# A change to a kernel

A Trainium2 kernel in Tile. Each change is traced through the code before it is run; then its result is given, and at the end why.

## The inputs

From the reference program:

~~~python
D_MODEL = 1024
BATCH = 1
SEQ = 512
DEPTH = 1
CHUNK = 64
Q_BLOCK = 128
EPS = 1e-6
DN_HEADS = 8
DN_DK = 128
DN_DV = 128
DN_CONV = 4
MLA_HEADS = 8
MLA_NOPE = 128
MLA_ROPE = 64
MLA_DV = 128
MLA_KV_RANK = 256
ROPE_THETA = 10000.0
D_FF = 2816
FFN_CONV = 3
DN_QK = DN_HEADS * DN_DK
DN_V = DN_HEADS * DN_DV
MLA_QD = MLA_HEADS * (MLA_NOPE + MLA_ROPE)
MLA_VD = MLA_HEADS * MLA_DV
IN_SPLITS = (DN_QK, DN_QK, DN_V, DN_V, DN_HEADS, DN_HEADS, MLA_QD, MLA_KV_RANK, MLA_ROPE, D_MODEL, D_MODEL)
D_IN = DN_QK * 2 + DN_V * 2 + DN_HEADS * 2 + MLA_QD + MLA_KV_RANK + MLA_ROPE + 2 * D_MODEL
PLE_DIM = 256
BRANCH_WIDTH = D_MODEL // 2
N_BRANCH = 4
SG_BLOCK = 128
SG_GROUPS = 4
SG_WIDTH = BRANCH_WIDTH
GLA_HEADS = 4
GLA_DK = 64
GLA_DV = BRANCH_WIDTH // GLA_HEADS
GLA_RANK = 16
GLA_TAU = 16.0
ATT_HEADS = 8
ATT_HD = BRANCH_WIDTH // ATT_HEADS
ATT_BAND = 9
MAX_REL = 256
REL_TABLE = CHUNK + MAX_REL
CONV_WIDTH = BRANCH_WIDTH
CONV_K = 31
D_FF_2 = 4 * D_MODEL
def setup_inputs(seed=0):
    out = dict(first_inputs(seed))
    for name, value in second_inputs(seed + 1).items():
        if name != "x":
            out[name + "_2"] = value
    return out
def setup_inputs(seed=0):
    import zlib
    import numpy as np
    out = dict(_drawn_inputs(seed))
    spreads = {}
    factors = {'norm1_w': 8.0,
     'dn_norm_w': 8.0,
     'mla_kv_norm_w': 8.0,
     'mla_w_uk': 3.143,
     'mla_q_norm_w': 8.0,
     'mla_k_norm_w': 8.0,
     'norm2_w': 7.398,
     'ffn_conv_b': 26.603,
     'sg_ln_g_2': 35.832,
     'sg_ln_b_2': 64.0,
     'gla_b_a_2': 16.563,
     'gla_norm_g_2': 31.984,
     'conv_dw_b_2': 70.896,
     'conv_ln_g_2': 200.0,
     'conv_ln_b_2': 200.0,
     'b_gate_2': 51.735,
     'norm3_g_2': 200.0,
     'b_ple_gate_2': 200.0,
     'norm1_g_2': 5.079,
     'sg_b_2': 25.296,
     'gla_w_a2_2': 4.927,
     'att_rel_bias_2': 31.533,
     'norm2_g_2': 8.0,
     'p_2': 8.0,
     'w_ple_gate_2': 8.0,
     'w_ple_2': 8.0}
    for name, (base, spread) in spreads.items():
        noise = np.random.default_rng([zlib.crc32(name.encode()), seed]).standard_normal(out[name].shape)
        drawn = base * np.exp(spread * noise) if base else spread * noise
        out[name] = __import__('jax').numpy.asarray(drawn.astype(out[name].dtype))
    for name, factor in factors.items():
        out[name] = (out[name] * factor).astype(out[name].dtype)
    return out
~~~

## The kernel

This version passes the check below. Parts that the changes do not touch are left out, as marked.

~~~python
from contextlib import ExitStack
import numpy as np
import concourse.bass as bass
import concourse.tile as tile
from concourse import mybir
F32 = mybir.dt.float32
F32R = mybir.dt.float32r
I32 = mybir.dt.int32
AF = mybir.ActivationFunctionType
ALU = mybir.AluOpType
AX = mybir.AxisListType
P = 128
T = 512
D = 1024
KD = 8
EPS = 1e-6
NEG = -1e30
VECS = [
    ("c", 8), ("b_ada", 48), ("norm1_w", 8), ("dn_conv", 96), ("dn_dt", 4), ("dn_alog", 4),
# ... lines 20 to 24 left out
VO = {}
# ... lines 26 to 30 left out
CONSTS = [
    ("ident", 128), ("ones", 128), ("cst", 4), ("inv", 1), ("sgn", 1),
# ... lines 33 to 37 left out
CO = {}
_o = 0
for _n, _c in CONSTS:
    CO[_n] = (_o, _c)
    _o += _c
NCST = _o
_o = 0
for _n, _c in DCONSTS:
    CO[_n] = (_o, _c)
# ... lines 47 to 52 stand in the diff
def constants():
    out = np.zeros((P, NCST), np.float32)
    outd = np.zeros((P, NDCST), np.float32)
    def put(name, a):
        o, n = CO[name]
        (outd if name in DNAMES else out)[:, o:o + n] = a
    j = np.arange(P)
    i64 = np.arange(64)
    half = j // 64
    put("ident", np.eye(P))
    put("ones", 1.0)
    put("bdones", half[:, None] == half[None, :])
    put("onesA", (half == 0)[:, None] * np.ones((1, P)))
    put("onesB", (half == 1)[:, None] * np.ones((1, P)))
# ... lines 67 to 76 left out
    put("eye16", np.eye(16).reshape(1, 256))
# ... lines 78 to 86 left out
def wtiles(w):
    k, n = w.shape
    return np.ascontiguousarray(w.reshape(k // P, P, n // P, P).transpose(2, 1, 0, 3))
def cols(v):
    return v.reshape(-1, P).T
def layout(i):
    a = {}
    a["xT"] = np.ascontiguousarray(i["x"][0].T.reshape(KD, P, T).transpose(1, 0, 2))
    a["pT"] = np.ascontiguousarray(i["p_2"][0, 0].T.reshape(2, P, T).transpose(1, 0, 2))
    a["pos"] = np.ascontiguousarray(i["positions"])
    a["consts"], a["dconsts"] = constants()
# ... lines 98 to 102 left out
    def halves(v):
        v = v.reshape(4, 2)
        return np.concatenate([np.broadcast_to(v[:, 0][None], (64, 4)), np.broadcast_to(v[:, 1][None], (64, 4))])
    parts = {
        "c": cols(i["c"][0]), "b_ada": cols(i["b_ada"][0]), "norm1_w": cols(i["norm1_w"][0]),
        "dn_conv": i["dn_conv_w"][0].reshape(4, 24, P).transpose(2, 1, 0).reshape(P, 96),
# ... lines 109 to 111 left out
        "qr": rope2(qn), "qrs": rope2s(qn), "kr": rope2(kn), "krs": rope2s(kn),
        "fcw": i["ffn_conv_w"][0].reshape(3, 22, P).transpose(2, 1, 0).reshape(P, 66),
        "fcb": cols(i["ffn_conv_b"][0]),
        "n1g": cols(i["norm1_g_2"][0]), "n2g": cols(i["norm2_g_2"][0]), "n3g": cols(i["norm3_g_2"][0]),
        "fg": cols(i["final_g_2"]), "bg": cols(i["b_gate_2"][0].reshape(-1)),
        "bple": cols(i["b_ple_gate_2"][0]),
        "cdw": i["conv_dw_w_2"][0].reshape(31, 4, P).transpose(2, 1, 0).reshape(P, 124),
        "cdb": cols(i["conv_dw_b_2"][0]), "clg": cols(i["conv_ln_g_2"][0]), "clb": cols(i["conv_ln_b_2"][0]),
        "gng": cols(i["gla_norm_g_2"][0]), "gba": cols(i["gla_b_a_2"][0]),
# ... lines 121 to 127 stand in the diff
    o = np.cumsum([0, 1024, 1024, 1024, 1024, 8, 8, 1536, 256, 64, 1024, 1024])
    q3 = w[:, o[6]:o[7]].reshape(D, 8, 192)
    a["w_dn"] = wtiles(w[:, :4096])
    a["w_misc"] = np.ascontiguousarray(
        np.concatenate([w[:, o[8]:o[9]], w[:, o[4]:o[6]]], axis=1).reshape(KD, P, 80).transpose(1, 0, 2))
    a["w_qn"] = wtiles(q3[:, :, :128].reshape(D, 1024))
    a["w_qr"] = wtiles(q3[:, :, 128:].reshape(D, 512))
    a["w_ckv"] = wtiles(w[:, o[7]:o[8]])
    a["w_gdn"] = wtiles(w[:, o[9]:o[10]])
    a["w_gml"] = wtiles(w[:, o[10]:o[11]])
    a["w_uk"] = wtiles(i["mla_w_uk"][0])
    a["w_uv"] = np.ascontiguousarray(i["mla_w_uv"][0].reshape(2, P, 4, 256).transpose(2, 1, 0, 3))
    for n in ("w_out_dn", "w_out_mla", "w_o"):
        a[n] = wtiles(i[n][0])
    a["ffn_up"] = wtiles(i["ffn_w_up"][0])
    a["ffn_down"] = wtiles(i["ffn_w_down"][0])
    w = i["w_in_2"][0]
    o = np.cumsum([0, 512, 512, 256, 256, 512, 512, 16, 512, 512, 512, 512, 512])
    def tok(m):
        return np.ascontiguousarray(m.reshape(KD, P, 2, 256).transpose(2, 1, 0, 3))
    for n, k in (("w_su", 0), ("w_gq", 2), ("w_gk", 3), ("w_gr", 5), ("w_aq", 7), ("w_ak", 8), ("w_ca", 10),
                 ("w_cg", 11)):
        a[n] = wtiles(w[:, o[k]:o[k + 1]])
    for n, k in (("w_sv", 1), ("w_gv", 4), ("w_av", 9)):
        a[n] = tok(w[:, o[k]:o[k + 1]])
    a["w_ga"] = np.ascontiguousarray(w[:, o[6]:o[7]].reshape(KD, P, 16).transpose(1, 0, 2))
    a["w_a2"] = np.ascontiguousarray(i["gla_w_a2_2"][0])
    a["sg_g"] = np.ascontiguousarray(i["sg_ln_g_2"])
    a["sg_bb"] = np.ascontiguousarray(i["sg_ln_b_2"])
    a["sg_w"] = np.ascontiguousarray(i["sg_w_2"][0].transpose(2, 0, 1))
    a["sg_b"] = np.ascontiguousarray(i["sg_b_2"][0].reshape(1, 512))
    r = i["att_rel_bias_2"][0]
    a["relp"] = np.ascontiguousarray(np.pad(r, ((0, 0), (64, 256)), mode="edge")[:, ::-1])
    a["w_br"] = np.stack([wtiles(i["w_branch_2"][0, n]) for n in range(4)])
    a["w_ga4"] = np.stack([wtiles(i["w_gate_2"][0, n]) for n in range(4)])
    a["w_out2"] = wtiles(i["w_out_2"][0])
    a["w_ff1"] = wtiles(i["w_ff1_2"][0])
    a["w_ff2"] = wtiles(i["w_ff2_2"][0])
    a["w_pg"] = wtiles(i["w_ple_gate_2"][0])
    a["w_ple"] = wtiles(i["w_ple_2"][0])
# ... lines 168 to 177 left out
def body(tc, A):
    with ExitStack() as ctx:
        _body(ctx, tc, A)
def _body(ctx, tc, A):
    nc = tc.nc
    PS = bass.MemoryType.PSUM
    def pool(name, bufs=1, space=None, side="left"):
        if space is None:
            return tc.tile_pool(name=name, bufs=bufs, side=side, reuse_waits="tile")
        return tc.tile_pool(name=name, bufs=bufs, space=space, reuse_waits="tile")
    const = ctx.enter_context(pool("const"))
    CS = const.tile([P, NCST], F32, name="CS")
    VS = const.tile([P, NV], F32, name="VS")
    mod = const.tile([P, 48], F32, name="mod")
    s1 = const.tile([P, KD], F32, name="s1")
    s2 = const.tile([P, KD], F32, name="s2")
    krraw = const.tile([64, T], F32, name="krraw")
    CH = 1024
    DC = [None]
    SP = [None]
    def C(name, i=0, n=None):
        o, m = CO[name]
        t = DC[0] if name in DNAMES else CS
        return t[:, o + i:o + (m if n is None else i + n)]
    def V(name, i=0, n=1):
        o, _ = VO[name]
        return VS[:, o + i:o + i + n]
    eps = C("cst", 0, 1)
    table = [None]
    before, group = [], []
    def after(i, others):
        for o in others:
            tc.add_manual_dep(i.ins, o.ins.name,
                              mybir.DependencyInfo(mybir.DependencyClass.NoSync, mybir.DependencyReason.DATA),
                              reason="table set order")
    def actf(func, **kw):
        if func not in (AF.Ln, AF.Exp):
            i = nc.scalar.activation(func=func, **kw)
            after(i, group)
            before.append(i)
            table[0] = None
            return i
        if table[0] is None:
            table[0] = tc.keep_in_program_order(nc.scalar.preload_act_table_set("natural_log_exp_and_others"))
            after(table[0], before)
            before.clear()
            group.clear()
        i = nc.scalar.activation(func=func, **kw)
        after(i, [table[0]])
        group.append(i)
        return i
    def acts(func, **kw):
        i = nc.scalar.activation(func=func, **kw)
        before.append(i)
        table[0] = None
        return i
    def rsqrt(pl, src, n, scale, bias):
# ... lines 235 to 237 left out
        nc.vector.tensor_scalar(out=a, in0=src, scalar1=scale, scalar2=bias, op0=ALU.mult, op1=ALU.add)
# ... lines 239 to 241 left out
        for _ in range(3):
            nc.vector.scalar_tensor_tensor(out=t, in0=y, scalar=-0.5, in1=y, op0=ALU.mult, op1=ALU.mult)
            nc.vector.tensor_tensor(out=t, in0=t, in1=a, op=ALU.mult)
            nc.vector.scalar_tensor_tensor(out=y, in0=t, scalar=1.5, in1=y, op0=ALU.add, op1=ALU.mult)
        return a, y
    def split_by(src, s, hi, lo):
        nc.scalar.activation(out=hi, in_=src, func=AF.Copy, scale=s)
        nc.vector.scalar_tensor_tensor(out=lo, in0=src, scalar=s, in1=hi.bitcast(F32), op0=ALU.mult, op1=ALU.subtract)
    def split(src, hi, lo):
        nc.scalar.activation(out=hi, in_=src, func=AF.Copy)
# ... lines 252 to 262 stand in the diff
        nc.sync.dma_start(out=raw[:, :m].rearrange("p (k c) -> p k c", k=kt), in_=src)
        split(raw[:, :m], hi[:, :m], lo[:, :m])
        return (hi[:, :m].rearrange("p (k c) -> p k c", k=kt), lo[:, :m].rearrange("p (k c) -> p k c", k=kt))
    def mm3(ps, wh, wl, xh, xl, start, stop):
        nc.tensor.matmul(ps, wh, xh, start=start, stop=False)
        nc.tensor.matmul(ps, wh, xl, start=False, stop=False)
        nc.tensor.matmul(ps, wl, xh, start=False, stop=stop)
    PSM = [None]
    def proj(w, xs, kt=KD, m=P, k0=0, ps=None, start=True, stop=True):
        xh, xl = xs
        wh, wl = w if isinstance(w, tuple) else wload(w, kt, m)
        if ps is None:
            ps = PSM[0].tile([P, T], F32, tag="mm", name="mm")
# ... lines 276 to 280 left out
    def ada_steps(pl):
        cb = pl.tile([P, D], F32, name="cb")
        nc.sync.dma_start(out=cb, in_=A["crow"].to_broadcast([P, D]))
        acts(func=AF.Silu, out=cb, in_=cb)
        def one(j):
            if j % 4 == 0:
                st["am"] = pl.tile([P, 4, 2], F32, tag="am", name="am", bufs=2)
            for jj in (j, j + 1):
                for q in range(2):
                    raw = pl.tile([P, T], F32, tag="adraw", name="adraw", bufs=2)
                    qs = slice(q * T, q * T + T)
                    nc.sync.dma_start(out=raw, in_=A["w_adaT"][12 + jj][:, qs])
                    nc.vector.tensor_tensor_reduce(out=raw, in0=raw, in1=cb[:, qs], scale=1.0, scalar=0.0,
                                                   op0=ALU.mult, op1=ALU.add, accum_out=st["am"][:, jj % 4, q:q + 1])
            if j % 4 == 2:
                o = mod[:, 14 + j:18 + j]
                nc.vector.tensor_tensor(out=o, in0=st["am"][:, :, 0], in1=st["am"][:, :, 1], op=ALU.add)
                nc.vector.tensor_tensor(out=o, in0=o, in1=V("b_ada", 14 + j, 4), op=ALU.add)
        st = {}
        return [lambda j=j: one(j) for j in range(0, 32, 2)]
    def rms_rstd(pl, pst, src, kt, n, eps_ap):
        ps = pst.tile([P, T], F32, tag="st", name="stps")
        acc = None
        for k in range(kt):
            sq = pl.tile([P, T], F32, tag="sq", name="sq", bufs=2)
            nc.scalar.activation(out=sq, in_=src(k), func=AF.Square)
            if k == 0:
                acc = sq
            elif k == 1:
                a2 = pl.tile([P, T], F32, tag="sqa", name="sqa", bufs=1)
                nc.vector.tensor_tensor(out=a2, in0=acc, in1=sq, op=ALU.add)
                acc = a2
            else:
                nc.vector.tensor_tensor(out=acc, in0=acc, in1=sq, op=ALU.add)
        nc.tensor.matmul(ps, C("ones"), acc, start=True, stop=True)
        r = pl.tile([P, T], F32, tag="rstd", name="rstd")
        actf(AF.Ln, out=r, in_=ps, scale=1.0 / n, bias=eps_ap)
        actf(AF.Exp, out=r, in_=r, scale=-0.5)
        return r
    SP[0] = ctx.enter_context(pool("stream", 3))
    actx = ExitStack()
    psx = ExitStack()
    PSM[0] = psx.enter_context(pool("psm", 2, PS))
    hp_ = actx.enter_context(pool("hp"))
# ... lines 325 to 414 stand in the diff
    eglA, eglB = small("eglA"), small("eglB")
    al, t1, t2 = small("al"), small("t1"), small("t2")
    ea = dB.tile([P, 4], F32, name="ea")
    bc4 = [P, 8, 4]
    mab = dA.tile([80, T], F32, tag="cacc", name="mab", bufs=2)
    def misc():
        mps = PS0.pop("misc")
        nc.scalar.activation(out=krraw, in_=mps[0:64], func=AF.Copy)
        nc.scalar.activation(out=mab[64:80], in_=mps[64:80], func=AF.Copy)
    def ab():
        aps = ppre.tile([P, T], F32, tag="pre", name="aps")
        selap = C("sel")
# ... lines 427 to 431 left out
        acts(func=AF.Tanh, out=beta, in_=apv[:, :, 4:8], scale=0.5)
        nc.vector.tensor_scalar(out=beta, in0=beta, scalar1=0.5, scalar2=0.5, op0=ALU.mult, op1=ALU.add)
        nc.vector.tensor_tensor(out=al, in0=apv[:, :, 0:4], in1=V("dn_dt", 0, 4).unsqueeze(1).to_broadcast(bc4),
                                op=ALU.add)
        actf(AF.Exp, out=ea, in_=V("dn_alog", 0, 4))
        nc.scalar.activation(out=t1, in_=al, func=AF.Abs)
        actf(AF.Exp, out=t1, in_=t1, scale=-1.0)
        actf(AF.Ln, out=t1, in_=t1, bias=C("cst", 1, 1))
# ... lines 440 to 443 left out
    def decay():
        gps = ppre.tile([P, T], F32, tag="pre", name="gps")
        Gf = G.rearrange("p c e -> p (c e)")
        for n, lh in enumerate(("trit", "bdones", "onesA", "onesB")):
            nc.tensor.matmul(gps[:, n * 32:n * 32 + 32], C(lh), Gf, start=True, stop=True)
# ... lines 449 to 451 left out
        actf(AF.Exp, out=egc, in_=gc)
        nc.vector.tensor_tensor(out=t1, in0=gv(1), in1=gc, op=ALU.subtract)
        actf(AF.Exp, out=kds, in_=t1)
        actf(AF.Exp, out=eglA, in_=gv(2))
        actf(AF.Exp, out=eglB, in_=gv(3))
    tri_b = C("tri").unsqueeze(1).to_broadcast([P, 8, 64])
    trin_b = C("trin").unsqueeze(1).to_broadcast([P, 8, 64])
# ... lines 459 to 461 left out
    Cl16 = dA.tile([P, 4, P], F32, name="Cl16")
    Cl32 = dA.tile([P, 4, P], F32, name="Cl32")
    nc.gpsimd.memset(Cl16, 0.0)
    nc.gpsimd.memset(Cl32, 0.0)
    ST = [dict() for _ in range(4)]
    bc = [P, 8, 64]
    def conv_silu(widx, dst):
        ps = PS0.pop(widx) if widx in PS0 else proj(A["w_dn"][widx], H)
        acc = dA.tile([P, T], F32, tag="cacc", name="cacc", bufs=2)
        nc.scalar.activation(out=acc, in_=ps, func=AF.Copy, scale=V("dn_conv", widx * 4 + 3))
        for s in range(1, 4):
            nc.vector.scalar_tensor_tensor(out=acc[:, s:], in0=ps[:, :T - s], scalar=V("dn_conv", widx * 4 + 3 - s),
                                           in1=acc[:, s:], op0=ALU.mult, op1=ALU.add)
        acts(func=AF.Silu, out=dst, in_=acc.rearrange("p (c t) -> p c t", t=64))
    def proj_steps(p):
        st = ST[p]
        def one(kind, h):
            if "KQ" not in st:
                st["KQ"] = kqp.tile([P, 8, 4, 64], F32, tag="KQ", name="KQ")
            if kind == 2 and "vf" not in st:
                st["vf"] = dA.tile([P, 8, 2, 64], F32, tag="vf", name="vf", bufs=2)
            if kind == 0:
                conv_silu(8 + 2 * p + h, st["KQ"][:, :, h])
            elif kind == 1:
# ... lines 486 to 489 left out
    def z_steps(p):
        st = ST[p]
        def one(h):
            zs = dB.tile([P, T], F32, tag=f"zs{h}", name=f"zs{h}")
            zps = proj(A["w_dn"][24 + 2 * p + h], H)
            acts(func=AF.Silu, out=zs, in_=zps)
            st[f"zs{h}"] = zs
        return [lambda h=h: one(h) for h in range(2)]
    def pre_steps(p):
        st = ST[p]
        def sums():
            ssp = pst.tile([P, T], F32, tag="st", name="ssp")
            for s in range(4):
                kind, h = divmod(s, 2)
                sq = dA.tile([P, 8, 64], F32, tag="dsq", name="dsq", bufs=2)
                nc.scalar.activation(out=sq, in_=st["KQ"][:, :, s], func=AF.Square)
                for c in range(8):
                    nc.tensor.matmul(ssp[64 * h:64 * h + 64, kind * 8 + c:kind * 8 + c + 1], sq[:, c],
                                     C("ones", 0, 1), start=True, stop=True)
# ... lines 509 to 522 left out
        def estep():
            GT = dA.tile([P, 8, 64], F32, tag="dsq", name="GT", bufs=2)
            nc.vector.tensor_tensor(out=GT, in0=tri_b, in1=G[:, :, p].unsqueeze(2).to_broadcast(bc), op=ALU.mult)
            gb = pst.tile([P, T], F32, tag="st", name="gb")
# ... lines 527 to 533 left out
            st["C"] = dA.tile([P, 8, 64], F32, tag="C", name="C")
            st["kd"], st["ut"], st["wt"], st["U"], st["X"], st["kp"], st["vt"] = [], [], [], [], [], [], []
        def kkstep(b):
            KQ, E, Cc = st["KQ"], st["E"], st["C"]
            kk = ppre.tile([P, 4, P], F32, tag="pre", name="kk")
# ... lines 539 to 558 left out
            tp = ppre.tile([P, 4, P], F32, tag="pre", name="tpk")
# ... lines 560 to 570 left out
            tp = ppre.tile([P, 4, P], F32, tag="pre", name="tpv")
# ... lines 572 to 614 left out
            pp = ppre.tile([P, 4, P], F32, tag="pre", name="pp")
# ... lines 616 to 618 left out
        def lvl_steps(b):
# ... lines 620 to 632 left out
                t["P"] = dA.tile([P, 4, P], F32, tag="Pb", name="Pb")
                pp = bdmm(Cl16, st["X"][b])
                nc.scalar.activation(out=t["P"], in_=pp, func=AF.Copy)
            def s1():
# ... lines 637 to 644 left out
                t["P"] = dA.tile([P, 4, P], F32, tag="Pb", name="Pb2")
# ... lines 646 to 665 left out
    def chain_steps(p):
        st = ST[p]
        def state(c):
            b, c4 = divmod(c, 4)
            if c == 0:
                st["o"] = dB.tile([P, 8, P], F32, tag="o", name="o")
                st["ss"] = dB.tile([P, 8], F32, tag="os", name="os", bufs=2)
                st["vn"] = st["ut"][0][:, 0]
                return
            S = st["S"]
# ... lines 676 to 686 left out
        def update(c):
            b, c4 = divmod(c, 4)
            o, vn, S = st["o"], st["vn"], st.get("S")
            if c < 7:
                Sn = dB.tile([P, 2, P], F32, tag="S", name="S", bufs=2)
                for h in range(2):
                    ss = psS.tile([P, P], F32, tag="S", name="ss")
                    nc.tensor.matmul(ss, st["kd"][b][64 * h:64 * h + 64, c4], vn[64 * h:64 * h + 64],
                                     start=True, stop=True)
                    if c == 0:
                        nc.vector.tensor_copy(out=Sn[:, h], in_=ss)
                    else:
                        egl = (eglA, eglB)[h]
                        nc.vector.scalar_tensor_tensor(out=Sn[:, h], in0=S[:, h], scalar=egl[:, c, p:p + 1],
                                                       in1=ss, op0=ALU.mult, op1=ALU.add)
# ... lines 702 to 704 left out
            nc.scalar.activation(out=o[:, c], in_=pc[:, 0], func=AF.Copy, scale=st["rq"][:, c:c + 1])
# ... lines 706 to 709 left out
            nc.scalar.activation(out=junk, in_=o[:, c], func=AF.Square, accum_out=st["ss"][:, c:c + 1])
        def post():
            o, os = st["o"], st["ss"]
            _, r = rsqrt(dB, os, 8, 1.0 / 128, EPS)
            nc.vector.tensor_tensor(out=o, in0=o, in1=r.unsqueeze(2).to_broadcast([P, 8, P]), op=ALU.mult)
            for b in range(2):
                tp = pch.tile([P, 4, P], F32, tag="c2", name="tpo")
                for c4 in range(4):
                    nc.tensor.transpose(tp[:, c4], o[:, 4 * b + c4], C("ident"))
                for h in range(2):
                    sl = slice(256 * b, 256 * b + 256)
                    nc.vector.scalar_tensor_tensor(
                        out=OA[:, 2 * p + h, sl].rearrange("p (c t) -> p c t", t=64), in0=tp[:, :, 64 * h:64 * h + 64],
                        scalar=V("dn_nw"), in1=st[f"zs{h}"][:, sl].rearrange("p (c t) -> p c t", t=64),
# ... lines 724 to 726 left out
    def gate_steps(wg, ms, tiles, alloc):
        def one(m):
            if m % 4 == 0:
                tiles.append(alloc())
            gp = proj(A[wg][m], H)
            acts(func=AF.Tanh, out=tiles[m // 4][:, m % 4], in_=gp, scale=0.5)
# ... lines 733 to 737 left out
    misc()
    for f in pj0[1:len(FIRST) - 1]:
        f()
    fpx.close()
    pch = dpx.enter_context(pool("pch", 1, PS))
    psS = dpx.enter_context(pool("psS", 2, PS))
    adas = ada_steps(dA)
    NADA = (0, 2, 2, 2, 4, 6)
    late = []
    for t in range(6):
# ... lines 748 to 750 left out
        if 1 <= t <= 4:
            pr, l0, l1 = pre_steps(t - 1)
        pj = pj0[len(FIRST) - 1:] if t == 0 else proj_steps(t) if t < 4 else gate_steps("w_gdn", range(4 * (t - 4), 4 * (t - 4) + 4), GT4, g_alloc)
        if t >= 2:
            pj[2:2] = z_steps(t - 2)
        na = NADA[t]
        ad, adas = adas[:na], adas[na:]
        merge((0, 0.9, ch), (0, 0.68, pr), (0.7, 1, l0), (0.04, 0.27, late), pj, (0, 0.5, ad), (0, 0.6, g0))
# ... lines 759 to 764 stand in the diff
    mctx = ExitStack()
    def ya_step(m):
        yp = proj(A["w_out_dn"][m], (OAs[:, 0], OAs[:, 1]))
        g = GT4[m // 4][:, m % 4]
        nc.vector.scalar_tensor_tensor(out=g, in0=g, scalar=1.0, in1=yp, op0=ALU.add, op1=ALU.mult)
    mpx = ExitStack()
    pst = mpx.enter_context(pool("mst", 1, PS))
    psc = mpx.enter_context(pool("psc", 2, PS))
    ptp = mpx.enter_context(pool("ptp", 1, PS))
    pov = mpx.enter_context(pool("pov", 1, PS))
# ... lines 775 to 782 left out
    def rope(raw, wn, wsn, dst, pl):
        sw = pl.tile([P, T], F32, tag="rsw", name="rsw", bufs=1)
        for b in range(4):
            s0 = 32 * (b ^ 1)
            nc.sync.dma_start(out=sw[32 * b:32 * b + 32], in_=raw[s0:s0 + 32])
        nc.vector.scalar_tensor_tensor(out=dst, in0=raw, scalar=V(wn), in1=cosT, op0=ALU.mult, op1=ALU.mult)
        nc.vector.scalar_tensor_tensor(out=sw, in0=sw, scalar=V(wsn), in1=sinT, op0=ALU.mult, op1=ALU.mult)
        nc.vector.tensor_tensor(out=dst, in0=dst, in1=sw, op=ALU.add)
    with pool("m0") as m0:
# ... lines 792 to 796 left out
        nc.vector.tensor_scalar(out=an, in0=tn, scalar1=C("inv"), scalar2=None, op0=ALU.mult)
# ... lines 798 to 803 left out
        actf(AF.Sin, out=sinT, in_=an)
        nc.scalar.activation(out=tn, in_=an, func=AF.Abs)
        actf(AF.Sin, out=cosT, in_=tn, scale=-1.0, bias=C("cst", 3, 1))
        nc.vector.tensor_scalar(out=sinT, in0=sinT, scalar1=C("sgn"), scalar2=None, op0=ALU.mult)
        ckv = m0.tile([P, 2, T], F32, name="ckv")
        for m in range(2):
            ps = proj(A["w_ckv"][m], H)
            nc.scalar.activation(out=ckv[:, m], in_=ps, func=AF.Copy)
        rs = rms_rstd(m0, pst, lambda k: ckv[:, k], 2, 256, eps)
        for m in range(2):
            nc.vector.scalar_tensor_tensor(out=ckv[:, m], in0=ckv[:, m], scalar=V("kvn", m), in1=rs,
                                           op0=ALU.mult, op1=ALU.mult)
            split(ckv[:, m], ckh[:, m], ckl[:, m])
# ... lines 817 to 819 left out
        nc.scalar.activation(out=ksq[0:64], in_=kr2[0:64], func=AF.Square)
        kro = m0.tile([P, T], F32, name="kro")
        rope(kr2, "kr", "krs", kro, m0)
        split(kro, krh, krl)
    yap = mctx.enter_context(pool("yap"))
    OAs = yap.tile([P, 2, KD, T], F32R, name="OAs")
    for h in range(8):
        split(OA[:, h], OAs[:, 0, h], OAs[:, 1, h])
    m2 = mctx.enter_context(pool("m2", 2))
    VT2 = kqp.tile([P, 2, 4, 2, P], F32, tag="KQ", name="VT2")
    MS = [dict() for _ in range(4)]
    def BLOCKS(sc, tr, pv):
        return [(sc, 0), (sc, 1), (tr, 0), (pv, 0), (tr, 1), (sc, 2), (pv, 1), (tr, 2), (sc, 3), (pv, 2), (tr, 3), (pv, 3)]
    def stageA(h):
        hp, hh = divmod(h, 2)
        st = MS[hp]
        rr = slice(64 * hh, 64 * hh + 64)
        def vstep():
            wh, wl = wload(A["w_uv"][hp], 2, 256)
            VT = VT2[:, hp % 2]
            for th in range(2):
                ps = PSM[0].tile([P, 2, 256], F32, tag="mm", name="vps")
# ... lines 842 to 848 left out
                nc.scalar.activation(out=VT[:, 2 * th:2 * th + 2].rearrange("p a h d -> p a (h d)"), in_=ps, func=AF.Copy)
            st["VT"] = VT
        def qrstep():
            qrr = m2.tile([P, T], F32, tag="qrr", name="qrr", bufs=1)
            ps = proj(A["w_qr"][hp], H)
            nc.scalar.activation(out=qrr, in_=ps, func=AF.Copy)
            qsq = m2.tile([P, T], F32, tag="qsq", name="qsq", bufs=1)
            nc.scalar.activation(out=qsq, in_=qrr, func=AF.Square)
# ... lines 857 to 863 left out
        def squares(src_ps):
            sq = m2.tile([P, T], F32, tag="msq", name="msq", bufs=1)
            nc.scalar.activation(out=sq, in_=src_ps, func=AF.Square)
            return sq
        def qstep():
            qps = proj(A["w_qn"][h], H)
            sq = squares(qps)
            nc.vector.tensor_tensor(out=sq[rr], in0=sq[rr], in1=st["qsq"][rr], op=ALU.add)
            s_ = pst.tile([P, T], F32, tag="st", name="mst")
            for b in range(4):
                nc.tensor.matmul(s_[:, b:b + 1], sq[:, b * P:b * P + P], C("ones", 0, 1), start=True, stop=True)
# ... lines 875 to 881 left out
        def kstep():
            kps = proj(A["w_uk"][h], (ckh, ckl), kt=2)
            sq = squares(kps)
            nc.vector.tensor_tensor(out=sq[0:64], in0=sq[0:64], in1=ksq[0:64], op=ALU.add)
            s_ = pst.tile([P, T], F32, tag="st", name="mst")
            nc.tensor.matmul(s_, C("ones"), sq, start=True, stop=True)
# ... lines 888 to 897 left out
        st = MS[hp]
# ... lines 899 to 945 left out
        acts(func=AF.Tanh, out=sgs[m], in_=gp, scale=0.5)
# ... lines 947 to 954 left out
    mctx.close()
    with pool("mx") as mx_:
        OBs = mx_.tile([P, 2, KD, T], F32R, name="OBs")
        MXs = mx_.tile([P, 2, KD, T], F32R, name="MXs")
        for h in range(8):
            split(OB[:, h], OBs[:, 0, h], OBs[:, 1, h])
# ... lines 961 to 971 left out
        rctx.close()
# ... lines 973 to 975 left out
        nc.sync.dma_start(out=X[:, 0:4], in_=A["xT"][:, 0:4])
        nc.sync.dma_start(out=X[:, 4:8], in_=A["xT"][:, 4:8])
        def norm_add(acc, k, sl=slice(0, T)):
            if k == 0:
                nc.scalar.activation(out=acc, in_=X[:, k], func=AF.Square)
            else:
                sq = nrm.tile([P, T], F32, tag="sq", name="sq", bufs=2)[:, sl]
                nc.scalar.activation(out=sq, in_=X[:, k, sl], func=AF.Square)
                nc.vector.tensor_tensor(out=acc[:, sl], in0=acc[:, sl], in1=sq, op=ALU.add)
        def norm_new():
            return nrm.tile([P, T], F32, tag="sqa", name="sqa")
        def norm_fin(acc, pst, power, n=D):
            ps = pst.tile([P, T], F32, tag="st", name="nps")
            nc.tensor.matmul(ps, C("ones"), acc, start=True, stop=True)
            r = nrm.tile([P, T], F32, tag="rstd", name="rstd")
            actf(AF.Ln, out=r, in_=ps, scale=1.0 / n, bias=eps)
            actf(AF.Exp, out=r, in_=r, scale=power)
            return r
        def xsplit(dst, k, g):
            nc.scalar.activation(out=dst[:, 0, k], in_=X[:, k], func=AF.Copy, scale=g)
            nc.vector.scalar_tensor_tensor(out=dst[:, 1, k], in0=X[:, k], scalar=g, in1=dst[:, 0, k].bitcast(F32),
                                           op0=ALU.mult, op1=ALU.subtract)
        plx = ExitStack()
# ... lines 999 to 1002 left out
        split(PT, PTs[:, 0], PTs[:, 1])
        acc = norm_new()
        for m in range(8):
            ps = proj(A["w_o"][m], (MXs[:, 0], MXs[:, 1]))
            nc.vector.scalar_tensor_tensor(out=X[:, m], in0=ps, scalar=mod[:, 16 + m:17 + m], in1=X[:, m],
                                           op0=ALU.mult, op1=ALU.add)
            norm_add(acc, m)
    actx.close()
    psm = PSM[0]
# ... lines 1012 to 1014 left out
    nc.vector.tensor_scalar(out=hs[:, 0:32], in0=V("bg", 0, 32), scalar1=0.5, scalar2=None, op0=ALU.mult)
    nc.vector.tensor_scalar(out=hs[:, 32:40], in0=V("bple", 0, 8), scalar1=0.5, scalar2=None, op0=ALU.mult)
    with pool("f2", 2) as f2, pool("fst", 1, PS) as pst:
        H2 = hx.tile([P, 2, KD, T], F32R, tag="H", name="H2")
        H2h, H2l = H2[:, 0], H2[:, 1]
        nc.vector.scalar_tensor_tensor(out=s2, in0=mod[:, 32:40], scalar=1.0, in1=V("norm2_w", 0, 8),
                                       op0=ALU.add, op1=ALU.mult)
        rstd = norm_fin(acc, pst, -0.5)
        for q in range(2):
            wh, wl = wload(A["w_ple"][4 * q:4 * q + 4].rearrange("m p k c -> p m k c"), 8, P)
            for m4 in range(4):
                ps = psm.tile([P, T], F32, tag="mm", name="plps")
# ... lines 1027 to 1029 left out
                nc.scalar.activation(out=pe, in_=ps, func=AF.Copy)
                nc.sync.dma_start(out=A["ple"][:, 4 * q + m4], in_=pe)
        for k in range(KD):
            h = f2.tile([P, T], F32, tag="nh", name="nh")
            nc.vector.scalar_tensor_tensor(out=h, in0=X[:, k], scalar=s2[:, k:k + 1], in1=rstd,
                                           op0=ALU.mult, op1=ALU.mult)
            nc.scalar.activation(out=H2h[:, k], in_=h, func=AF.Identity, bias=mod[:, 24 + k:25 + k])
            nc.vector.scalar_tensor_tensor(out=H2l[:, k], in0=h, scalar=mod[:, 24 + k:25 + k],
                                           in1=H2h[:, k].bitcast(F32), op0=ALU.add, op1=ALU.subtract)
        plx.close()
        with pool("f1") as f1:
            FF = f1.tile([P, 2, 22, T], F32R, name="FF")
            for f in range(22):
                pa = proj(A["ffn_up"][f], (H2h, H2l))
                fa = f2.tile([P, T], F32, tag="facc", name="facc")
                nc.scalar.activation(out=fa, in_=pa, func=AF.Identity, scale=V("fcw", f * 3 + 2), bias=V("fcb", f))
                for s in range(1, 3):
                    nc.vector.scalar_tensor_tensor(out=fa[:, s:], in0=pa[:, :T - s], scalar=V("fcw", f * 3 + 2 - s),
# ... lines 1048 to 1053 stand in the diff
            acc = norm_new()
            for m in range(8):
                ps = None
                for k0, k1 in ((0, 8), (8, 15), (15, 22)):
                    ps = proj(A["ffn_down"][m][:, k0:k1], (FF[:, 0], FF[:, 1]), kt=k1 - k0, k0=k0, ps=ps,
                              start=(k0 == 0), stop=(k1 == 22))
                nc.vector.scalar_tensor_tensor(out=X[:, m], in0=ps, scalar=mod[:, 40 + m:41 + m], in1=X[:, m],
# ... lines 1061 to 1067 stand in the diff
    XN_ = (XN[:, 0], XN[:, 1])
    XU_ = (XU[:, 0], XU[:, 1])
    MG = x1p.tile([P, KD, T], F32, name="MG")
    sgp = bctx.enter_context(pool("sgp", 2))
    def tok_steps(w, dst_fn):
        ws = {}
        def one(hf, tb):
            if tb == 0:
                ws[hf] = [wload(w[hf][:, 4 * q:4 * q + 4], 4, 256) for q in range(2)]
            ps = psm.tile([P, T], F32, tag="mm", name="tps")
# ... lines 1078 to 1087 left out
    def branch_steps(n, Y, last=None):
        def one(m):
            gp = proj(A["w_ga4"][n, m], XN_)
            sg = sgp.tile([P, T], F32, tag="sg", name="bsg")
            acts(AF.Tanh, out=sg, in_=gp, scale=0.5, bias=hs[:, n * 8 + m:n * 8 + m + 1])
# ... lines 1093 to 1101 left out
    vax = ExitStack()
    vap = vax.enter_context(pool("vap", 1))
    va = vap.tile([P, 4, T], F32, name="va")
    avt = tok_steps(A["w_av"], lambda tb, sl, ps: nc.scalar.activation(out=va[:, tb, sl], in_=ps, func=AF.Copy))
    cx = ExitStack()
    cay = cx.enter_context(pool("cay", 1))
    cax = ExitStack()
    ca = cax.enter_context(pool("ca", 1))
    cpx = ExitStack()
    pst = cpx.enter_context(pool("cst", 1, PS))
    rstd1 = norm_fin(acc, pst, -0.5)
    cdh = ca.tile([P, 124], F32, name="cdh")
    nc.vector.tensor_scalar(out=cdh, in0=V("cdw", 0, 124), scalar1=0.5, scalar2=None, op0=ALU.mult)
    cps, ycs = {}, {}
    def conf_proj(m):
        raw = m < 2
        src = XU_ if raw else XN_
        gp = proj(A["w_cg"][m], src)
        sg = sgp.tile([P, T], F32, tag="sg", name="csg")
        if raw:
            nc.vector.tensor_tensor(out=sg, in0=gp, in1=rstd1, op=ALU.mult)
            acts(AF.Tanh, out=sg, in_=sg, scale=0.5)
        else:
            acts(AF.Tanh, out=sg, in_=gp, scale=0.5)
        ap_ = proj(A["w_ca"][m], src)
        cp = ca.tile([P, T + 30], F32, tag="cp", name="cp", bufs=4)
        nc.gpsimd.memset(cp[:, 0:30], 0.0)
        if raw:
# ... lines 1130 to 1134 left out
        nc.scalar.activation(out=yc, in_=cp[:, 30:], func=AF.Identity, scale=cdh[:, m * 31 + 30:m * 31 + 31],
                             bias=V("cdb", m))
        cps[m], ycs[m] = cp, yc
    def conv(m, r):
        for s in r:
# ... lines 1140 to 1142 left out
            if s == r[0]:
                tc.keep_in_program_order(i)
    def xn_steps():
        def one(k):
            h = ca.tile([P, T], F32, tag="nh", name="nh", bufs=2)
            nc.vector.scalar_tensor_tensor(out=h, in0=X[:, k], scalar=V("n1g", k), in1=rstd1, op0=ALU.mult, op1=ALU.mult)
            split(h, XN[:, 0, k], XN[:, 1, k])
# ... lines 1150 to 1160 left out
            YAD[0] = hx.tile([P, 2, 2, 4, T], F32R, tag="H", name="YAD")
# ... lines 1162 to 1179 left out
        acts(AF.Gelu_apprx_tanh, out=u[:, m], in_=ps)
    mvs = sa.tile([P, 4, 2], F32, name="mvs")
    def sln():
# ... lines 1183 to 1186 left out
        _, r = rsqrt(sa, mvs[:, :, 1], 4, 1.0, EPS)
# ... lines 1188 to 1194 left out
        ps = dst.tile([P, T], F32, tag="st", name="mxp")
# ... lines 1196 to 1232 left out
        ps = pst.tile([P, T], F32, tag="st", name="cps")
        for m in range(4):
            nc.tensor.matmul(ps, C("ones"), ycs[m], start=(m == 0), stop=(m == 3))
# ... lines 1236 to 1238 left out
    def conf_var():
        cacc = norm_new()
        for m in range(4):
            if m == 0:
                nc.scalar.activation(out=cacc, in_=ycs[0], func=AF.Square)
            else:
                sq = nrm.tile([P, T], F32, tag="sq", name="csq", bufs=2)
# ... lines 1246 to 1252 left out
        acts(AF.Silu, out=ycs[m], in_=ycs[m], scale=V("clg", m), bias=V("clb", m))
# ... lines 1254 to 1263 left out
    pst = gst
# ... lines 1265 to 1268 left out
        ps = gst.tile([P, T], F32, tag="st", name="zps")
# ... lines 1270 to 1274 left out
        actf(AF.Exp, out=zb, in_=zb, scale=-1.0)
        actf(AF.Ln, out=zb, in_=zb, bias=C("cst", 1, 1))
# ... lines 1277 to 1285 left out
        actf(AF.Exp, out=za, in_=za)
        actf(AF.Exp, out=tot, in_=tot)
# ... lines 1288 to 1292 left out
        tp = gst.tile([P, 4, P], F32, tag="st", name="tpg")
# ... lines 1294 to 1314 left out
        op_ = gst.tile([P, 4, P], F32, tag="st", name="ogp")
# ... lines 1316 to 1323 left out
    def g_norm():
        _, r = rsqrt(gs, ost.rearrange("p a h -> p (a h)"), 16, 1.0 / 128, EPS)
# ... lines 1326 to 1333 left out
        acts(AF.Tanh, out=rg, in_=ps, scale=0.5)
# ... lines 1335 to 1339 left out
        tp = gst.tile([P, 4, P], F32, tag="st", name="tpo2")
# ... lines 1341 to 1391 left out
        st = {}
# ... lines 1393 to 1452 left out
    HN = hx.tile([P, 2, KD, T], F32R, tag="H", name="HN")
    acc = norm_new()
# ... lines 1455 to 1462 left out
    with pool("lp", 1) as lp, pool("lp2", 2) as lp2, pool("hst", 2, PS) as pst:
# ... lines 1464 to 1466 left out
        with pool("hp3", 1) as hp3:
            for half in range(2):
# ... lines 1469 to 1475 left out
                if half == 1:
                    HG = hx.tile([P, 2, KD, T], F32R, tag="H", name="HG")
                    acc = norm_new()
# ... lines 1479 to 1491 left out
        acc = norm_new()
        rstd = nrm.tile([P, T], F32, name="rstdf")
# ... lines 1494 to 1506 left out
            ps = pst.tile([P, T], F32, tag="st", name="nps")[:, :w]
            nc.tensor.matmul(ps, C("ones"), acc[:, sl], start=True, stop=True)
# ... lines 1509 to 1524 left out
            gp = psm.tile([P, T], F32, tag="mm", name="gph")[:, :T // 2]
# ... lines 1526 to 1537 left out
def kernel(**inputs):
# ... lines 1539 to 1541 left out
    arrays, A = {}, {}
    for name, a in layout({k: np.asarray(v) for k, v in inputs.items()}).items():
        arrays[f"in_{name}"] = a
        A[name] = nc.dram_tensor(f"in_{name}", a.shape, mybir.dt.from_np(a.dtype), kind="ExternalInput").ap()
    A["scr"] = nc.dram_tensor("scr", (4, 3, 64, 16, 16), F32, kind="Internal").ap()
    A["toep"] = nc.dram_tensor("toep", (8, P, T), F32, kind="Internal").ap()
# ... lines 1548 to 1554 left out
~~~

## The check

Each version is built for the chip and then run in the instruction-level simulator with its race detector on. The run must end, and the outputs must be finite and agree with the reference within bounds. A version can fail by a data race, a semaphore race, a deadlock, NaN or inf, wrong values, a read of memory that it has not written, or a refusal by the build. The simulator fills memory that was never written with NaN and refuses most reads of bytes that still belong to an earlier tile. Tile gives a tile its slot at its first write; tiles of one tag take their slots in the order in which the code first writes them, while other ready work may be reordered; a deadlock over slots is found when the kernel is built.

## Change 1, to the kernel above

~~~diff
--- before.py
+++ after.py
@@ -47,6 +47,7 @@
     _o += _c
 NDCST = _o
 DNAMES = {_n for _n, _ in DCONSTS}
+WARM = 18
 C1 = 6.28125
 C2 = 0.0019350051879882812
 C3 = float(np.float32(2 * np.pi - C1 - C2))
@@ -121,7 +122,7 @@
     }
     a["vecs"] = np.ascontiguousarray(np.concatenate([parts[n] for n, _ in VECS], axis=1))
     wa = i["w_ada"][0]
-    a["w_ada1"] = wtiles(wa[:, D:D + T])
+    a["w_ada1"] = np.ascontiguousarray(wa[:, D:D + T].reshape(4, 2, P, T).transpose(0, 2, 1, 3))
     a["w_adaT"] = np.ascontiguousarray(np.delete(wa.T.reshape(12, 4, P, D), 2, axis=0).reshape(44, P, D))
     a["crow"] = np.ascontiguousarray(i["c"][0].reshape(1, D))
     w = i["w_in"][0]
@@ -252,11 +253,12 @@
         nc.vector.tensor_tensor(out=lo, in0=src, in1=hi.bitcast(F32), op=ALU.subtract)
     def wload(src, kt, n, own=None):
         sp = SP[0]
-        raw = sp.tile([P, CH], F32, tag="raw", name="raw", bufs=2)
         if own is None:
+            raw = sp.tile([P, CH], F32, tag="raw", name="raw", bufs=2)
             hi = sp.tile([P, CH], F32R, tag="hi", name="hi")
             lo = sp.tile([P, CH], F32R, tag="lo", name="lo")
         else:
+            raw = own.tile([P, CH], F32, tag="ad", name="praw", bufs=15)
             hi = own.tile([P, CH], F32R, tag="phi", name="phi", bufs=len(FIRST))
             lo = own.tile([P, CH], F32R, tag="plo", name="plo", bufs=len(FIRST))
         m = kt * n
@@ -325,90 +327,103 @@
     H2t = hp_.tile([P, 2, KD, T], F32R, name="H")
     H = (H2t[:, 0], H2t[:, 1])
     rctx = ExitStack()
-    FIRST = (8, "misc", 9, 0, 1)
+    FIRST = ("misc", 8, 9, 0, 1)
     dpx = ExitStack()
     pst = dpx.enter_context(pool("pst", 1, PS))
     ppre = dpx.enter_context(pool("ppre", 1, PS))
     fpx = ExitStack()
     pfirst = fpx.enter_context(pool("pfirst", 3, PS))
+    pz = fpx.enter_context(pool("pz", 1, PS))
     PS0 = {}
+    dcx = ExitStack()
+    dcp = dcx.enter_context(pool("dcp"))
+    DCt = dcp.tile([P, NDCST], F32, name="DC")
+    DC[0] = DCt
     with pool("w0", 1) as w0:
         nc.sync.dma_start(out=VS, in_=A["vecs"])
         X0 = w0.tile([P, KD, T], F32, name="X0")
         nc.sync.dma_start(out=X0[:, 0:4], in_=A["xT"][:, 0:4])
+        nc.sync.dma_start(out=X0[:, 4:8], in_=A["xT"][:, 4:8])
+        nc.sync.dma_start(out=CS, in_=A["consts"])
+        wz = w0.tile([P, P + T], F32R, name="wz")
+        nc.gpsimd.memset(wz.bitcast(F32), 0.0)
+        zps = pz.tile([P, T], F32, tag="z", name="zero")
+        for _ in range(WARM):
+            nc.tensor.matmul(zps, wz[:, 0:P], wz[:, P:], start=True, stop=True)
+        csil = w0.tile([P, KD], F32, name="csil")
+        acts(func=AF.Silu, out=csil, in_=V("c", 0, 8))
+        def ad_tile():
+            return w0.tile([P, D], F32, tag="ad", name="ad", bufs=15)
+        row_ps = pst.tile([P, T], F32, tag="st", name="adrow")
+        for q in range(4):
+            raw = ad_tile().rearrange("p (k c) -> p k c", k=2)
+            nc.sync.dma_start(out=raw, in_=A["w_ada1"][q])
+            for k in range(2):
+                nc.tensor.matmul(row_ps[0:1], csil[:, 2 * q + k:2 * q + k + 1], raw[:, k],
+                                 start=(q + k == 0), stop=(q == 3 and k == 1))
+        row = w0.tile([1, T], F32, name="adrow0")
+        nc.scalar.activation(out=row, in_=row_ps[0:1], func=AF.Copy)
+        colp = pz.tile([P, T], F32, tag="z", name="adcol")
+        for i in range(4):
+            nc.tensor.matmul(colp[:, i:i + 1], row[:, i * P:i * P + P], C("ones")[0:1, 0:1], start=True, stop=True)
         cb = w0.tile([P, D], F32, name="cb0")
         nc.sync.dma_start(out=cb, in_=A["crow"].to_broadcast([P, D]))
-        nc.sync.dma_start(out=CS, in_=A["consts"])
-        nc.sync.dma_start(out=X0[:, 4:8], in_=A["xT"][:, 4:8])
-        csil = w0.tile([P, KD], F32, name="csil")
-        acts(func=AF.Silu, out=csil, in_=V("c", 0, 8))
         acts(func=AF.Silu, out=cb, in_=cb)
         am = w0.tile([P, 16], F32, name="am0")
-        adc = ppre.tile([P, T], F32, tag="pre", name="adc")
-        def ad_tile():
-            return w0.tile([P, D], F32, tag="ad", name="ad", bufs=10)
         def on_dve(j, m):
             raw = ad_tile()
             nc.sync.dma_start(out=raw, in_=A["w_adaT"][j])
             nc.vector.tensor_tensor_reduce(out=raw, in0=raw, in1=cb, scale=1.0, scalar=0.0,
                                            op0=ALU.mult, op1=ALU.add, accum_out=am[:, m:m + 1])
-        def on_pe(k):
-            raw = ad_tile().rearrange("p (k c) -> p k c", k=KD)
-            nc.sync.dma_start(out=raw, in_=A["w_ada1"][k])
-            for kk in range(KD):
-                nc.tensor.matmul(adc[:, k:k + 1], raw[:, kk], csil[:, kk:kk + 1], start=(kk == 0), stop=(kk == KD - 1))
-        def mods(k):
-            nc.vector.tensor_tensor(out=mod[:, k:k + 2], in0=am[:, k:k + 2], in1=V("b_ada", k, 2), op=ALU.add)
-            src = adc if k < 4 else am[:, 8:16]
-            nc.vector.tensor_tensor(out=mod[:, 8 + k:10 + k], in0=src[:, k:k + 2], in1=V("b_ada", 8 + k, 2), op=ALU.add)
-            nc.vector.scalar_tensor_tensor(out=s1[:, k:k + 2], in0=mod[:, 8 + k:10 + k], scalar=1.0,
-                                           in1=V("norm1_w", k, 2), op0=ALU.add, op1=ALU.mult)
+        def sadd(out, a, b):
+            nc.vector.tensor_tensor(out=out, in0=a, in1=b, op=ALU.add)
+        acc = w0.tile([P, T], F32, name="acc0")
+        for k in range(KD):
+            sq = acc if k == 0 else w0.tile([P, T], F32, tag="sq", name="sq", bufs=2)
+            nc.scalar.activation(out=sq, in_=X0[:, k], func=AF.Square)
+            if k:
+                sadd(acc, acc, sq)
+        ss = ppre.tile([P, T], F32, tag="pre", name="ssx")
+        nc.tensor.matmul(ss, C("ones"), acc, start=True, stop=True)
+        rstd = w0.tile([P, T], F32, name="rstd")
+        actf(AF.Ln, out=rstd, in_=ss, scale=1.0 / D, bias=eps)
+        actf(AF.Exp, out=rstd, in_=rstd, scale=-0.5)
         W0 = {}
         def first_w(i):
             if i == "misc":
                 W0[i] = wload(A["w_misc"], KD, 80, w0)
             else:
                 W0[i] = wload(A["w_dn"][i], KD, P, w0)
-            PS0[i] = (PSM[0] if len(PS0) < 2 else pfirst).tile([P, T], F32, tag="mm", name="mm")
-        ss = pst.tile([P, T], F32, tag="st", name="ssx")
+            PS0[i] = (PSM[0] if i in FIRST[:2] else pfirst).tile([P, T], F32, tag="mm", name="mm")
+        sadd(mod[:, 8:12], colp[:, 0:4], V("b_ada", 8, 4))
+        nc.vector.scalar_tensor_tensor(out=s1[:, 0:4], in0=mod[:, 8:12], scalar=1.0, in1=V("norm1_w", 0, 4),
+                                       op0=ALU.add, op1=ALU.mult)
+        order = {0: 8, 1: 9, 2: "misc", 3: 0, 4: 1}
         for k in range(KD):
-            sq = w0.tile([P, T], F32, tag="sq", name="sq", bufs=3)
-            nc.scalar.activation(out=sq, in_=X0[:, k], func=AF.Square)
-            nc.tensor.matmul(ss, C("ones"), sq, start=(k == 0), stop=(k == KD - 1))
-        rstd = w0.tile([P, T], F32, name="rstd")
-        actf(AF.Ln, out=rstd, in_=ss, scale=1.0 / D, bias=eps)
-        actf(AF.Exp, out=rstd, in_=rstd, scale=-0.5)
-        for k in range(0, KD, 2):
-            for kk in (k, k + 1):
-                if kk < 4:
-                    on_pe(kk)
-                else:
-                    on_dve(4 + kk, 8 + kk)
-                on_dve(kk, kk)
-            if k == 0:
-                first_w(FIRST[0])
-                first_w(FIRST[1])
-            elif k // 2 + 1 < len(FIRST):
-                first_w(FIRST[k // 2 + 1])
-            mods(k)
-            for kk in (k, k + 1):
-                nc.vector.tensor_tensor(out=X0[:, kk], in0=X0[:, kk], in1=rstd, op=ALU.mult)
-                nc.scalar.activation(out=X0[:, kk], in_=X0[:, kk], func=AF.Identity, scale=s1[:, kk:kk + 1],
-                                     bias=mod[:, kk:kk + 1])
-                split(X0[:, kk], H[0][:, kk], H[1][:, kk])
+            if k >= 4:
+                on_dve(4 + k, 8 + k)
+                sadd(mod[:, 8 + k:9 + k], am[:, 8 + k:9 + k], V("b_ada", 8 + k))
+                nc.vector.scalar_tensor_tensor(out=s1[:, k:k + 1], in0=mod[:, 8 + k:9 + k], scalar=1.0,
+                                               in1=V("norm1_w", k), op0=ALU.add, op1=ALU.mult)
+            on_dve(k, k)
+            sadd(mod[:, k:k + 1], am[:, k:k + 1], V("b_ada", k))
+            nc.vector.tensor_tensor(out=X0[:, k], in0=X0[:, k], in1=rstd, op=ALU.mult)
+            nc.scalar.activation(out=X0[:, k], in_=X0[:, k], func=AF.Identity, scale=s1[:, k:k + 1],
+                                 bias=mod[:, k:k + 1])
+            split(X0[:, k], H[0][:, k], H[1][:, k])
+            if k < len(FIRST):
+                first_w(order[k])
         for k in range(KD):
             for i in FIRST:
                 o = PS0[i][:80] if i == "misc" else PS0[i]
                 mm3(o, W0[i][0][:, k], W0[i][1][:, k], H[0][:, k], H[1][:, k], k == 0, k == KD - 1)
+        nc.sync.dma_start(out=DCt, in_=A["dconsts"])
     oap = rctx.enter_context(pool("oap", 1, side="right"))
     kqp = rctx.enter_context(pool("kqp", 3, side="right"))
     OA = oap.tile([P, KD, T], F32, tag="oab", name="OA")
     dctx = ExitStack()
     dA = dctx.enter_context(pool("dA"))
     dB = dctx.enter_context(pool("dB"))
-    DCt = dA.tile([P, NDCST], F32, name="DC")
-    DC[0] = DCt
-    nc.sync.dma_start(out=DCt, in_=A["dconsts"])
     def small(name):
         return dB.tile([P, 8, 4], F32, name=name)
     beta, G, gc, egc, kds = small("beta"), small("G"), small("gc"), small("egc"), small("kds")
@@ -759,6 +774,7 @@
         late = l1
     dpx.close()
     dctx.close()
+    dcx.close()
     OB = oap.tile([P, KD, T], F32, tag="oab", name="OB")
     PI = 3.1415925
     yg = rctx.enter_context(pool("yg2", 1, side="right"))
@@ -1048,6 +1064,10 @@
                                                    in1=fa[:, s:], op0=ALU.mult, op1=ALU.add)
                 actf(AF.Gelu, out=fa, in_=fa)
                 pv = proj(A["ffn_up"][22 + f], (H2h, H2l))
+                if f % 4 == 0 and 4 <= f < 20:
+                    h = f // 2 - 2
+                    tc.keep_in_program_order(nc.sync.dma_start(
+                        out=A["toep"][h:h + 2], in_=bass.AP(A["relp"].tensor, 128 + 640 * h, [[640, 2], [-1, P], [1, T]])))
                 nc.vector.tensor_tensor(out=fa, in0=pv, in1=fa, op=ALU.mult)
                 split(fa, FF[:, 0, f], FF[:, 1, f])
             XU = hx.tile([P, 2, KD, T], F32R, tag="H", name="XU")
@@ -1061,7 +1081,6 @@
                                                op0=ALU.mult, op1=ALU.add)
                 norm_add(acc, m)
                 xsplit(XU, m, V("n1g", m))
-    nc.sync.dma_start(out=A["toep"], in_=bass.AP(A["relp"].tensor, 128, [[640, 8], [-1, P], [1, T]]))
     bctx = ExitStack()
     x1p = bctx.enter_context(pool("x1p", 1))
     XN = x1p.tile([P, 2, KD, T], F32R, name="XN")
~~~

### Trace

1. The hunks in order:
   - `WARM = 18` is a new Python integer.
   - `w_ada1` changes from `wtiles` layout to shape (4, 128, 2, 512).
   - `wload` with `own` takes `raw` from `own`'s tag "ad" (15 bufs, [128, 1024]) instead of the stream tag "raw".
   - The prologue reorders `FIRST`, adds PSUM pool `pz` and SBUF pool `dcp` holding `DCt`, adds the zero matmuls on `wz`, and computes modulation columns 8..11 as a row (`row_ps`, `row`, `colp`). It sums squares in `acc0`, moves `ss` to `ppre`, and rewrites the loop over k.
   - `dcx.close()` is added after `dctx.close()`.
   - The `toep` copy is split into four DMAs inside the FFN loop, and the single DMA is removed.

2. Does the new `w_ada1` agree with its reader? The source slice is [1024, 512]. `.reshape(4, 2, P, T).transpose(0, 2, 1, 3)` puts source row (2q+k)*128+p at [q, p, k, :]. The tile is `ad_tile().rearrange("p (k c) -> p k c", k=2)`, i.e. [128, 2, 512], equal to `A["w_ada1"][q]`. At q=0,k=0 the stationary operand is `csil[:, 0:1]`; at q=1,k=1 it is column 3, rows 384..511; at q=3,k=1 it is column 7, rows 896..1023. `csil` comes from `cols(c)`, whose column j holds elements 128j+p, so the contraction agrees. `start` holds only at q=k=0 and `stop` only at the eighth matmul. The output is [1, 512] fp32, 2048 bytes, one bank.

3. Does the row return to columns properly? `row` is copied from `row_ps[0:1]` by ScalarE, which may read PSUM. For i=0..3, `matmul(colp[:, i:i+1], row[:, i*P:i*P + P], C("ones")[0:1, 0:1])` has K=1, M=128, N=1, giving colp[p, i] = row[128i+p]. Each has `start=True` in the same bank. The Trainium skill's PSUM page states that `first_mm` clears bits and not data, and no column is accumulated afterwards, so columns 0..2 survive. Then `sadd(mod[:, 8:12], colp[:, 0:4], V("b_ada", 8, 4))` has one PSUM input and one SBUF input. Source columns 1024..1535 are chunks 8..11, as required.

4. Is the zero-matmul operand written? `wz` is [128, 640] F32R; `nc.gpsimd.memset(wz.bitcast(F32), 0.0)` covers all of it through the same tile, in SBUF, which GpSimd may write. The 18 matmuls read columns 0..127 and 128..639. The unusual point is an F32R operand whose producer wrote it as F32: would a build check demand an F32R producer? Zero is exact in either format, but the Trainium skill does not say whether such a check exists. This remains a build risk rather than a found fault. `zps` is never read, and `colp` takes the same "z" slot after the last zero matmul. That write is also TensorE, and it waits on no reader.

5. PSUM count: psm 2 + pst 1 + ppre 1 + pfirst 3 + pz 1 = 8 banks, exactly the eight available. `fpx.close()` releases `pz` and `pfirst` before `pch` and `psS` open, so the later total does not grow. `row_ps` uses the pst slot and `ss` the ppre slot. Both readers (the Copy into `row`, the Ln) precede any successor tile of those tags in the code.

6. Slots of "ad": 4 row tiles, then `on_dve` gives 1 for each of k=0..3 and 2 for each of k=4..7, i.e. 12, plus 5 `praw`: 21 allocations over 15 slots. The code order is 4 rows, k=0 (dve 0, praw 8), k=1 (dve, praw 9), k=2 (dve, praw misc), k=3 (dve, praw 0), which makes 12; k=4 brings dve(8), dve(4), praw 1, reaching 15. The 16th, at k=5, can reuse the slot of the first row tile, whose readers need only `csil` and its DMA. The 21st, at k=7, is the sixth reuse; the praw of widx 8 is freed by `split`, which needs no later tile. phi and plo have 5 slots for 5 weights, so the final matmuls holding them block nobody. No cycle forms.

7. Is the changed order in `FIRST` consistent? `order` allocates 8, 9, misc, 0, 1. `PSM[0] if i in FIRST[:2]` sends misc and 8 to psm (2 bufs), while 9, 0 and 1 go to pfirst (3 bufs). First writes occur in the last loop as misc, 8, 9, 0, 1. There is a live slot for each, so the difference from call order cannot block. The length stays 5, so `pj0[1:len(FIRST) - 1]` selects the same steps. `PS0` is keyed by widx, not by position.

8. The modulation loop: for k=0..3, `s1[:, 0:4]` is already made from `mod[:, 8:12]`. At k=4, `on_dve(8, 12)` reads `w_adaT[8]`. Deleting group 2 of 12 moves chunk 12 to index 8, so am[:,12] is chunk 12. At k=7 index 11 is chunk 15. `on_dve(k, k)` gives shifts 0..7. Every `mod[:, k]` and `s1[:, k]` is written before the Identity that reads it. `am` has 16 columns; columns 8..11 are unwritten, and only `am[:, 8 + k:9 + k]` for k≥4 and `am[:, k:k + 1]` are read.

9. Sum of squares: at k=0 `sq` is `acc`, written by Square; for k=1..7 each new `sq` is added through `sadd(acc, acc, sq)`. One matmul with ones then sums 1024 terms. It is equal to the old eight-matmul accumulation up to rounding. `C("ones")` lies in `CS`, whose DMA now precedes the readers in code. Both `acts` Silus enter `before`, so the table preload follows them.

10. `DCt`: `DC[0] = DCt` is set early, but its write `dma_start(out=DCt, in_=A["dconsts"])` precedes the dn readers such as `C("tri")` and `C("trit")`. Names read inside w0 are `ones` and `cst`, both in `CONSTS`. On the left side `dcp` is entered before w0, dA and dB, and is closed after `dctx`, so the nesting is last-in first-out among the printed pools.

11. Space at w0, in bytes per partition: X0 16384, ad 61440, phi+plo 40960, cb 4096, sq 4096, acc 2048, rstd 2048, wz 2560, row 2048, csil+am about 96: 135,776. Stream is raw 8192 + hi 12288 + lo 12288 = 32,768; hp is 32,768. Together 201,312 against about 208 KiB, leaving about 11,500. Against that stand krraw 2048, mod 192, s1 and s2 64, `VS` near 2000 from the listed vectors, and `CS` and `DCt`. CS+DCt may therefore use roughly 7,300 bytes, about 1,800 columns. The visible names account for CS 262 or more; trit, bdones, onesA, onesB 512, if 128 each; tri and trin 128; eye16 256; and sel, whose width is left out. `CONSTS` and `DCONSTS` are partly left out, so the total cannot be closed. It is a narrow margin, without a shown overflow.

12. `toep`: f = 4, 8, 12, 16 give h = 0, 2, 4, 6. The source offset 128+640h-p+t, relative to row h, spans 1 to 639, inside the 640-wide row (320+64+256). The next row adds 640. The four destinations are disjoint and cover 0..7. The source is an input tensor, so the DMAs wait for no producer of it. They are earlier than the old DMA, hence before the same readers, whose lines are left out. `h` becomes an integer after the k-loop that used it as a tile has finished. Keeping them in program order adds edges from earlier to later work only.

13. Weighing: no certain fault appears. The riskiest new accesses are the F32R zero operand, whose bytes are closed by the `wz.bitcast(F32)` memset, and the w0 footprint, whose unprinted part must stay under about 7,300 bytes. The row-to-column arithmetic closes at step 3. The forecast is a pass, with a build refusal as the main alternative.

Verdict before the run: it passes the check (chance of passing: 77 in 100).

### Result

The version passed the check. It also gave the right result on a Trainium2 chip.

## Why change 1 passed

A near version produced NaN or inf:

~~~text
NonfiniteError: toep has 65536 nan elements, 100%
~~~

From that version to this one:

~~~diff
--- before.py
+++ after.py
@@ -1065,4 +1065,8 @@
                 actf(AF.Gelu, out=fa, in_=fa)
                 pv = proj(A["ffn_up"][22 + f], (H2h, H2l))
+                if f % 4 == 0 and 4 <= f < 20:
+                    h = f // 2 - 2
+                    tc.keep_in_program_order(nc.sync.dma_start(
+                        out=A["toep"][h:h + 2], in_=bass.AP(A["relp"].tensor, 128 + 640 * h, [[640, 2], [-1, P], [1, T]])))
                 nc.vector.tensor_tensor(out=fa, in0=pv, in1=fa, op=ALU.mult)
                 split(fa, FF[:, 0, f], FF[:, 1, f])
~~~

`toep` is an `Internal` DRAM tensor of shape (8, 128, 512), so it holds only what the kernel puts there. The change removes its one printed writer, the DMA after the FFN. It replaces that with four DMAs under `if f % 4 == 0 and 4 <= f < 20`.

At f = 4, 8, 12 and 16, `h = f // 2 - 2` gives 0, 2, 4 and 6, and `A["toep"][h:h + 2]` covers heads 0 to 7 once each. The source index inside a row is 128 - p + t, from 1 to 639. The padded row has 320 + 64 + 256 = 640 values, so no access leaves it.

The near version lacks just these four added lines. Its message, `toep has 65536 nan elements, 100%`, counts 128 × 512 = 65536, which is one head. The likely failing access is a read of one wholly unwritten head; the reader's lines are left out. The rule comes from the check: memory never written is filled with NaN. The near version was not run on a chip; there the bytes would be whatever that DRAM held, so the bias would likely be wrong.

The rest of the change also held. `colp` returns chunks 8 to 11 as columns, the PSUM pools total exactly 8 banks, and the w0 pools fit.

The trace in hindsight. Step 12 decided it: four disjoint destinations covering heads 0 to 7, with source indices 1 to 639 inside 640. Step 13 nevertheless ranked the `wz` operand and the space as riskiest and did not name `toep`.

The pass settles two open doubts. The build accepts the F32R operand zeroed through `wz.bitcast(F32)` (step 4), and `CS` and `DCt` fit beside the 201,312 bytes of step 11.

Steps that leaned on unprinted lines: 7 on the definition of `pj0`, 10 on which names stand in `DCONSTS`, 11 on constant widths of "128 each", and 12 on the readers of `toep`. Step 12's remark on the edges of `tc.keep_in_program_order` was a guess about the builder.

To carry over. When one DMA that fills an internal DRAM tensor is deleted and replaced by conditional slices inside a loop, list the trips that fire, check that their destinations cover the whole tensor, and check that each source pattern stays inside its row.
